# A change to a kernel

A Trainium2 kernel in raw Bass. Each change is traced through the code before it is run; then its result is given, and at the end why.

## The inputs

From the reference program:

~~~python
D_MODEL = 2048
BATCH = 1
SEQ = 256
DEPTH = 2
HEAD_DIM = 128
HEADS_PER_MIXER = D_MODEL // HEAD_DIM // 4
D_MIX = 4 * HEADS_PER_MIXER * HEAD_DIM
Q_BLOCK = 128
GRID_W = 64
NORM_EPS = 1e-6
ROPE_THETA = 10000.0
A_HEADS = HEADS_PER_MIXER
A_HALF = HEAD_DIM // 2
B_HEADS = HEADS_PER_MIXER
B_Q_RANK = 512
B_KV_RANK = 256
B_NOPE = 128
B_ROPE = 64
B_V = HEAD_DIM
C_HEADS = HEADS_PER_MIXER
C_KV_HEADS = C_HEADS // 2
D_HEADS = HEADS_PER_MIXER
D_PATTERNS = ((128, 1), (512, 4), (2048, 16))
D_PAD = max(w // 2 for w, _ in D_PATTERNS)
REL_BUCKETS = 32
REL_MAX_DIST = 1024
REL_HEADS = A_HEADS + D_HEADS
FFN_HIDDEN = -(-(8 * D_MODEL) // (3 * 256)) * 256
A_W = A_HEADS * HEAD_DIM
C_QW = C_HEADS * HEAD_DIM
C_KVW = C_KV_HEADS * HEAD_DIM
D_W = D_HEADS * HEAD_DIM
IN_SIZES = (A_W, A_W, A_W, B_Q_RANK, B_KV_RANK, B_ROPE, C_QW, C_KVW, C_KVW, D_W, D_W, D_W)
IN_COLS = sum(IN_SIZES)
SPLIT_POINTS = tuple(sum(IN_SIZES[:i + 1]) for i in range(len(IN_SIZES) - 1))
def setup_inputs(seed: int = 0) -> dict:
    key = jax.random.key(seed)
    ks = jax.random.split(key, 18)
    f32 = jnp.float32
    def nrm(k, shape, scale):
        return jax.random.normal(k, shape, f32) * scale
    def gain(k, shape):
        return 1.0 + 0.02 * jax.random.normal(k, shape, f32)
    return {
        'x': nrm(ks[0], (BATCH, SEQ, D_MODEL), 1.0),
        'rel_bias': nrm(ks[1], (REL_BUCKETS, REL_HEADS), 0.5),
        'norm_mix_pre': gain(ks[2], (DEPTH, D_MODEL)),
        'norm_mix_post': gain(ks[3], (DEPTH, D_MODEL)),
        'norm_ffn_pre': gain(ks[4], (DEPTH, D_MODEL)),
        'norm_ffn_post': gain(ks[5], (DEPTH, D_MODEL)),
        'w_in': nrm(ks[6], (DEPTH, D_MODEL, IN_COLS), D_MODEL ** -0.5),
        'diff_lambda': nrm(ks[7], (DEPTH, 4, A_HALF), 0.1),
        'diff_subln': gain(ks[8], (DEPTH, HEAD_DIM)),
        'mla_q_norm': gain(ks[9], (DEPTH, B_Q_RANK)),
        'mla_kv_norm': gain(ks[10], (DEPTH, B_KV_RANK)),
        'mla_w_uq': nrm(ks[11], (DEPTH, B_Q_RANK, B_HEADS * (B_NOPE + B_ROPE)), B_Q_RANK ** -0.5),
        'mla_w_ukv': nrm(ks[12], (DEPTH, B_KV_RANK, B_HEADS * (B_NOPE + B_V)), B_KV_RANK ** -0.5),
        'gqa_q_norm': gain(ks[13], (DEPTH, HEAD_DIM)),
        'gqa_k_norm': gain(ks[14], (DEPTH, HEAD_DIM)),
        'w_out': nrm(ks[15], (DEPTH, D_MIX, D_MODEL), D_MIX ** -0.5),
        'w_gate_up': nrm(ks[16], (DEPTH, D_MODEL, 2 * FFN_HIDDEN), D_MODEL ** -0.5),
        'w_down': nrm(ks[17], (DEPTH, FFN_HIDDEN, D_MODEL), FFN_HIDDEN ** -0.5),
    }
def setup_inputs(seed=0):
    import zlib
    import numpy as np
    out = dict(_drawn_inputs(seed))
    spreads = {}
    factors = {'norm_ffn_post': 3.565,
     'diff_subln': 8.936,
     'mla_q_norm': 8.0,
     'mla_kv_norm': 8.0,
     'gqa_q_norm': 8.0,
     'gqa_k_norm': 8.0}
    for name, (base, spread) in spreads.items():
        noise = np.random.default_rng([zlib.crc32(name.encode()), seed]).standard_normal(out[name].shape)
        drawn = base * np.exp(spread * noise) if base else spread * noise
        out[name] = jnp.asarray(drawn.astype(out[name].dtype))
    for name, factor in factors.items():
        out[name] = (out[name] * factor).astype(out[name].dtype)
    return out
~~~

## The kernel

This version passes the check below. Parts that the changes do not touch are left out, as marked.

~~~python
from contextlib import ExitStack
import numpy as np
import concourse.bass as bass
from concourse import mybir
from concourse.alu_op_type import AluOpType as ALU
F32 = mybir.dt.float32
F32R = mybir.dt.float32r
ACT = mybir.ActivationFunctionType
AX_X = mybir.AxisListType.X
P = 128
LAYERS, D, SEQ = 2, 2048, 256
TT = SEQ // P
KT = D // P
HID = 5632
EPS = 1e-6
SLAB = 2048
CH = 512
A_Q, A_K, A_V, B_CQ, B_CKV, B_KPE = 0, 512, 1024, 1536, 2048, 2304
C_Q, C_K, C_V, D_Q, D_K, D_V = 2560, 3072, 3328, 3584, 4096, 4608
PAD_AT, PAD = 2368, 192
IN_COLS = 4928
Q_RANK, KV_RANK, NOPE, ROPE = 512, 256, 128, 64
C_HEADS, C_KV = 4, 2
IN_ORDER = ((B_CQ, 512), (B_CKV, 320), (C_Q, 512), (C_K, 512),
            (A_Q, 512), (A_K, 512), (A_V, 512), (D_Q, 512), (D_K, 512), (D_V, 512))
MLA_SIZE = (2048, 1024, 2048)
GU_CHUNKS, DN_SLABS = 22, 44
def quarter_of(kind, c, j):
    return [(kind, c, 4 * j, 4, CH)]
FRONT = [quarter_of("in", 0, j) for j in range(4)]
FRONT += [[("in", 1, k0, n, IN_ORDER[1][1])] for k0, n in ((0, 6), (6, 6), (12, 4))]
FRONT += [quarter_of("in", c, j) for c in (2, 3) for j in range(4)]
S_MLA = len(FRONT)
FRONT += [[("mla", 0, 0, 4, 512)], [("mla", 1, 0, 4, 256)], [("mla", 2, 4, 2, 512), ("mla", 3, 4, 2, 512)]]
FRONT += [quarter_of("in", c, j) for c in range(4, 10) for j in range(4)]
S_OUT = len(FRONT)
# ... lines 37 to 39 left out
IN_SLABS = 39
S_GU = len(FRONT)
S_DN = S_GU + 4 * GU_CHUNKS
SLABS = S_DN + DN_SLABS
SIZE = [sum(n * width for *_, n, width in pieces) for pieces in FRONT]
ENDS = [("in", c) for c in range(4)] + [("mla", j) for j in range(4)] + [("in", c) for c in range(4, 10)]
ENDS += [("out", c) for c in range(4)]
C_GU = len(ENDS)
C_DN = C_GU + GU_CHUNKS
CHUNKS = C_DN + 4
ORDER = {e: n for n, e in enumerate(ENDS)}
def last_slab(chunk):
    return max(s for s, pieces in enumerate(FRONT) if chunk in [f[:2] for f in pieces])
ENDED = {last_slab(e): e for e in ENDS}
G_FFN, G_CQ, G_CKV, G_SUB, LAM0, ONE_LAM0 = 0, 16, 20, 22, 23, 24
N_COLS = 25
G_CQN, G_CKN = N_COLS, N_COLS + P
N_SMALL = N_COLS + 2 * P
UNITS = [(g, h) for g in "BCAD" for h in range(4)]
NU = len(UNITS)
FIRST = {"B": 39, "C": 51, "A": 63, "D": 80}
START = {FIRST[g] + 3 * h: u for u, (g, h) in enumerate(UNITS)}
SCORE, EXP, TURN, OUT = 1, 2, 4, 5
REL = 2 * SEQ - 1
LATENT_AT = 18
SQ_C_AT = 42
A_SQUARE, A_NORM, A_TURN = 78, 82, (84, 87)
MIX_AT = {"B": 0, "C": 4, "A": 8, "D": 12}
EARLY = 6
def unit(half, step):
    return START.get(half - step)
def build(nc, x_d, w_in, w_mla, w_out, w_gu, w_dn, small_d, gain_d, gqa_d, post_mix, post_ffn, lam_d, rel_d,
          ident_d, rope_d, axial_d, out_d):
    ctx = ExitStack()
    with ctx:
        def sb(name, shape, dt=F32):
            return ctx.enter_context(nc.sbuf_tensor(name, shape, dt))
        def sem(name):
            return ctx.enter_context(nc.semaphore(name))
        ps = ctx.enter_context(nc.psum_tensor("ps", [P, 8, CH], F32))
        rel_rows = nc.dram_tensor("rel_rows", (8, P * REL), F32, kind="Internal").ap()
        x = sb("x", [P, TT, D])
        y = sb("y", [P, TT, D])
        h_hi = sb("h_hi", [P, KT, SEQ], F32R)
        h_lo = sb("h_lo", [P, KT, SEQ], F32R)
        big = sb("big", [P, 44 * SEQ])
        qkv = big[:, 0:TT * 5120].rearrange("p (t n) -> p t n", t=TT)
        hid = big[:, :].rearrange("p (k n) -> p k n", k=44)
        raw = sb("raw", [P, 2, SLAB])
        w_hi = sb("w_hi", [P, 2, SLAB], F32R)
        w_lo = sb("w_lo", [P, 2, SLAB], F32R)
        bias = sb("bias", [P, 8, SEQ + P])
        c_hi = sb("c_hi", [P, 6, SEQ], F32R)
        c_lo = sb("c_lo", [P, 6, SEQ], F32R)
        work = sb("work", [P, 3072])
        qkT = work[:, 0:512]
        PT = work[:, 512:1024]
        prob = work[:, 1024:3072].rearrange("p (b m n) -> p b m n", b=2, m=2)
        gpost = work[:, 1024:3072]
        y_flat = y[:].rearrange("p t n -> p (t n)")
        sg = y_flat[:, 0:1024].rearrange("p (b t n) -> p b t n", b=2, t=TT)
# ... lines 101 to 141 left out
        nmax = sb("nmax", [P, 2, 4])
        esum = sb("esum", [P, 2, 4])
        rsum = sb("rsum", [P, 2, 4])
        rlam = sb("rlam", [P, 2, 2])
        rel_pack = tmp[0:32, 0:512 + 8 + 512]
        oh_s = tmp[0:32, 0:512]
        rel_s = tmp[0:32, 512:520]
        lnc_s = tmp[0:8, 520:1032]
        relrow_s = tmp[0:8, 0:512]
        heads_out = qkv[:, :, C_Q:C_Q + 512].rearrange("p t (h d) -> p h t d", h=4)
        qb = y[:, :, 0:768]
        kvb = y[:, :, 768:1792]
        loaded = [sem("loaded0"), sem("loaded1")]
        hi_done = sem("hi_done")
        lo_done = sem("lo_done")
        used = sem("used")
        acc_free = sem("acc_free")
        x_load = [sem(f"x_load{c}") for c in range(4)]
        i_load, s_load, l_load = sem("i_load"), sem("s_load"), sem("l_load")
        x_ready = sem("x_ready")
        c_load = sem("c_load")
        r_load = sem("r_load")
        rel_mm, rel_sum, rel_out, rel_in = sem("rel_mm"), sem("rel_sum"), sem("rel_out"), sem("rel_in")
        y_g1, y_g0 = sem("y_g1"), sem("y_g0")
        set_up = sem("set_up")
# ... lines 167 to 190 left out
        DVE_OWN, POOL_OWN = 41, 27
        block = ctx.enter_context(nc.Block())
        def heads_hi_lo(k):
            return (c_hi, c_lo) if k < EARLY else (h_hi, h_lo)
        def qkv_of(g, h, t):
            if g == "B":
                q = qb[:, t, h * (NOPE + ROPE):h * (NOPE + ROPE) + NOPE]
                return q, kvb[:, t, h * 2 * P:h * 2 * P + P], kvb[:, t, h * 2 * P + P:(h + 1) * 2 * P]
            q0, k0, v0 = {"A": (A_Q, A_K, A_V), "C": (C_Q, C_K, C_V), "D": (D_Q, D_K, D_V)}[g]
            kv = h // (C_HEADS // C_KV) if g == "C" else h
            return tuple(qkv[:, t, c + n * P:c + (n + 1) * P] for c, n in ((q0, h), (k0, kv), (v0, kv)))
        def scale_of(g):
            return {"A": 64, "B": NOPE + ROPE, "C": P, "D": P}[g] ** -0.5
        def slab_view(buf, slot, kts, cols):
            return buf[:, slot, 0:kts * cols].rearrange("p (k n) -> p k n", k=kts)
        @block.sync
        def _(sp):
            sp.dma_start(x[:, :, 0:CH], x_d[:, :, 0:CH].rearrange("t p n -> p t n")).then_inc(x_load[0], 16)
            sp.dma_start(rel_pack, rel_d).then_inc(r_load, 16)
            sp.dma_start(gain_all[:], gain_d).then_inc(s_load, 16)
            def load(la, s, src, size=SLAB):
                sp.wait_ge(lo_done, la * SLABS + s + 1)
                sp.dma_start(raw[:, s_slot(s), 0:size], src).then_inc(loaded[s_slot(s)], 16)
            def s_slot(s):
                return s % 2 if isinstance(s, int) else s_par[0]
            s_par = [0]
            def stream(la, w, base, count, first, per_layer):
                with sp.Fori(0, count // 2) as i:
                    for par in range(2):
                        s_par[0] = par
                        load(la, i * 2 + (base + par),
                             w[bass.ds(la * per_layer + i * 2 + (first + par), 1)].rearrange("a p n -> (a p) n"))
            with sp.Fori(0, LAYERS) as la:
                stream(la, w_in, 0, 4, 0, IN_SLABS)
                def load_in(s):
                    load(la, s, w_in[bass.ds(la * IN_SLABS + s, 1), :, 0:SIZE[s]].rearrange("a p n -> (a p) n"), SIZE[s])
                for s in range(4, 8):
                    load_in(s)
                stream(la, w_in, 8, 6, 8, IN_SLABS)
                load_in(14)
                at = 0
                for j, size in enumerate(MLA_SIZE):
                    load(la, S_MLA + j, w_mla[bass.ds(la, 1), :, at:at + size].rearrange("a p n -> (a p) n"), size)
                    at += size
                stream(la, w_in, S_MLA + len(MLA_SIZE), 24, S_MLA, IN_SLABS)
                stream(la, w_out, S_OUT, 16, 0, 16)
                stream(la, w_gu, S_GU, 4 * GU_CHUNKS, 0, 4 * GU_CHUNKS)
                stream(la, w_dn, S_DN, DN_SLABS, 0, DN_SLABS)
            for c in range(4):
                sp.wait_ge(x_ready, 4 + LAYERS * 8 - 4 + c + 1)
                sp.dma_start(out_d[:, :, c * CH:(c + 1) * CH].rearrange("t p n -> p t n"),
                             x[:, :, c * CH:(c + 1) * CH]).then_inc(stored, 16)
            sp.wait_ge(stored, 64)
        @block.gpsimd
        def _(pool):
# ... lines 246 to 248 left out
            def link(ins):
                own[0] += 1
                ins.then_inc(pool_own, 1)
                pool.wait_ge(pool_own, layer[0] * POOL_OWN + own[0])
            def rstd(out, mean, var, n):
                link(g.tensor_tensor(var, mean, eps_row[:, 0:n], ALU.add))
                return g.tensor_tensor(out, var, mhalf[:, 0:n], ALU.pow)
            for buf, value in ((mhalf[:], -0.5), (eps_row[:], EPS), (inv_head[:], 1.0 / P),
                               (inv_rank[:, 0:2], 1.0 / Q_RANK), (yss[:, :, 4:5], EPS), (inv_rank[:, 2:4], 1.0 / KV_RANK)):
                g.memset(buf, value).then_inc(set_up, 1)
            pool.wait_ge(set_up, 6)
            def set_gain(at):
                g.tensor_copy(g_mix[:], gain_all[:, at, :].rearrange("p a n -> p (a n)")).then_inc(gain_ok, 1)
            pool.wait_ge(s_load, 16)
            set_gain(slice(LAYERS - 1, LAYERS))
            pool.wait_ge(x_load[0], 16)
            pool.sem_inc(x_ready, 1)
            pool.wait_ge(loaded[0], 16)
            for c in range(1, 4):
                g.dma_start(x[:, :, c * CH:(c + 1) * CH],
                            x_d[:, :, c * CH:(c + 1) * CH].rearrange("t p n -> p t n")).then_inc(x_load[c], 16)
            g.dma_start(rope[:], rope_d).then_inc(c_load, 16)
            g.dma_start(axial[:], axial_d).then_inc(c_load, 16)
            g.dma_start(small_all[:, :, 0:N_COLS], small_d).then_inc(c_load, 16)
            g.dma_start(small_all[:, :, G_CQN:N_SMALL],
                        gqa_d.to_broadcast([P, LAYERS, 2 * P])).then_inc(c_load, 16)
            for c in range(1, 4):
                pool.wait_ge(x_load[c], 16)
                pool.sem_inc(x_ready, 1)
            pool.wait_ge(c_load, 64)
            pool.wait_ge(lam_a, 1)
            g.tensor_tensor(lam_d1[:], lam_e[:, :, 0], lam_e[:, :, 1], ALU.subtract).then_inc(set_up, 1)
            pool.wait_ge(set_up, 7)
            g.tensor_tensor(lam_all[:], lam_d1[:], small_all[:, :, LAM0], ALU.add).then_inc(set_up, 1)
            pool.wait_ge(set_up, 8)
            pool.wait_ge(rel_sum, 1)
            rows = rel_rows.rearrange("h (q r) -> h q r", r=REL)
            for n in range(4):
                g.dma_start(rows[2 * n:2 * n + 2],
                            relrow_s[2 * n:2 * n + 2, 0:REL].unsqueeze(1).to_broadcast([2, P, REL])).then_inc(rel_out, 16)
                pool.wait_ge(rel_out, 16 * n + 16)
            with pool.Fori(0, LAYERS) as la:
                layer[0] = la
                own[0] = 0
                pool.wait_ge(x_ready, la * 8 + 4)
                g.tensor_copy(small[:], small_all[:, bass.ds(la, 1), :].rearrange("p a n -> p (a n)")).then_inc(params, 1)
                link(g.tensor_copy(lam[:], lam_all[:, bass.ds(la, 1)]))
                g.tensor_tensor(gsub[:], small[:, G_SUB:G_SUB + 1], small[:, ONE_LAM0:ONE_LAM0 + 1], ALU.mult).then_inc(params, 1)
                pool.wait_ge(xsq, la * 2 + 1)
                rstd(rs[:], xss[:], xvar[:], TT).then_inc(rs_ok, 1)
                def fetch_bias(n):
                    src = bass.AP(rel_rows.tensor, 2 * n * P * REL + P - 1, [[REL - 1, P], [P * REL, 2], [1, SEQ + P]])
                    g.dma_start(bias[:, 2 * n:2 * n + 2, :], src).then_inc(rel_in, 16)
                fetch_bias(0)
                fetch_bias(1)
                lat = qkv[:, :, B_CQ:B_CQ + 768]
                tl = tmp[:].rearrange("p (t n) -> p t n", t=TT)
                pool.wait_ge(acc_free, la * CHUNKS + ORDER["in", 1] + 3)
                g.tensor_tensor(tl, lat, lat, ALU.mult).then_inc(sq_b, 1)
                pool.wait_ge(ss_b, la + 1)
                link(g.tensor_tensor(bmean[:], bss[:], inv_rank[:], ALU.mult))
                rstd(brs[:], bmean[:], bvar[:], 4).then_inc(brs_ok, 1)
                def rotate(x1, x2, cos, sin, t1, t2, t3, t4, done=None):
                    g.tensor_tensor(t1, x1, cos, ALU.mult)
                    g.tensor_tensor(t2, x2, sin, ALU.mult)
                    g.tensor_tensor(t3, x2, cos, ALU.mult)
                    link(g.tensor_tensor(t4, x1, sin, ALU.mult))
                    g.tensor_tensor(x1, t1, t2, ALU.subtract)
                    link(g.tensor_tensor(x2, t3, t4, ALU.add))
                def parts(shape):
                    n = int(np.prod(shape))
                    return [shaped(tmp[:, i * 384:i * 384 + n], shape) for i in range(4)]
                def shaped(ap, shape):
                    if len(shape) == 2:
                        return ap.rearrange("p (a b) -> p a b", a=shape[0])
                    return ap.rearrange("p (a b c) -> p a b c", a=shape[0], b=shape[1])
# ... lines 325 to 327 left out
                fetch_bias(2)
                pool.wait_ge(acc_free, la * CHUNKS + ORDER["mla", 1] + 3)
                for t in range(TT):
                    qh = qb[:, t, :].rearrange("p (h d) -> p h d", d=NOPE + ROPE)[:, :, NOPE:NOPE + ROPE]
# ... lines 332 to 336 left out
                cqk = qkv[:, :, C_Q:C_Q + 768]
                pool.wait_ge(acc_free, la * CHUNKS + ORDER["in", 3] + 3)
                link(g.tensor_tensor(tl, cqk, cqk, ALU.mult))
                g.sem_inc(sq_c, 1)
                pool.wait_ge(ss_c, la + 1)
                link(g.tensor_tensor(cmean[:], css[:], inv_head[:], ALU.mult))
                link(rstd(crs[:], cmean[:], cvar[:], 12))
# ... lines 344 to 350 left out
                for t in range(TT):
# ... lines 352 to 354 left out
                    rotate(pair[:, :, :, 0, :], pair[:, :, :, 1, :], cos, sin, *parts((6, 2, 32)))
                g.sem_inc(c_ok, 1)
                pool.wait_ge(ao_ss, la + 1)
                link(g.tensor_tensor(amean[:], ass[:], inv_head[:, 0:8], ALU.mult))
                rstd(ars[:], amean[:], avar[:], 8).then_inc(ao_rs, 1)
                pool.wait_ge(y_sum, la * 2 + 1)
                g.tensor_tensor(rsy[:], ysum[:], mhalf[:, 0:TT], ALU.pow).then_inc(rsy_ok, 1)
                pool.wait_ge(xsq, la * 2 + 2)
                rstd(rs[:], xss[:], xvar[:], TT).then_inc(rs_ok, 1)
                set_gain(bass.ds(la, 1))
                pool.wait_ge(y_sum, la * 2 + 2)
                g.tensor_tensor(rsy[:], ysum[:], mhalf[:, 0:TT], ALU.pow).then_inc(rsy_ok, 1)
                if own[0] != POOL_OWN:
                    raise ValueError(f"POOL_OWN = {own[0]}")
        @block.scalar
        def _(act):
            a = nc.scalar
            la_ = [0]
            def hi(s, size=SLAB):
                k, par = s
                act.wait_ge(loaded[par], (la_[0] * (SLABS // 2) + k) * 16 + 16)
                act.wait_ge(used, (la_[0] * (SLABS // 2) + k) * 2 + (par + 1))
                a.activation(w_hi[:, par, 0:size], raw[:, par, 0:size], ACT.Copy).then_inc(hi_done, 1)
            def hx(n):
                gain = g_mix if n == 0 else small[:, G_FFN:G_FFN + KT]
                for b in range(8):
                    if n == 0 and b in (1, 2):
                        hi((0, b - 1))
                    act.wait_ge(hx_tr, (la_[0] * 2 + n) * 8 + b + 1)
                    for kk in range(2):
                        k = 2 * b + kk
                        last = a.activation(h_hi[:, k, :], ps[:, 4 + b % 4, kk * SEQ:(kk + 1) * SEQ],
                                            ACT.Copy, scale=gain[:, k:k + 1])
                    last.then_inc(hx_hi, 1)
                hi((1, 0) if n == 0 else (S_GU // 2 + 1, 0))
                act.wait_ge(x_ready, la_[0] * 8 + (4 * n + 4))
                if n == 1:
                    act.dma_start(gpost, post_ffn[bass.ds(la_[0], 1), :].to_broadcast([P, D])).then_inc(post_load, 16)
                for t in range(TT):
                    last = a.activation(y[:, t, :], x[:, t, :], ACT.Square, scale=D ** -0.5,
                                        accum_out=xss[:, t:t + 1])
                last.then_inc(xsq, 1)
            def y_squares(end, banks, quarter, before, between=None):
                act.wait_ge(*end)
                act.wait_ge(y_sq, before * 2)
                for t in range(TT):
                    if t == 1:
                        act.wait_ge(y_g1, before)
                    a.activation(tmp[:, t * CH:(t + 1) * CH], ps[:, banks + t, :], ACT.Square, scale=D ** -0.5,
                                 accum_out=yss[:, t, quarter]).then_inc(y_sq, 1)
                    if t == 0 and between:
                        between()
            def front_hi(s):
                hi((s // 2, s % 2), SIZE[s] if s < S_GU else SLAB)
            def take(chunk):
                la, (kind, c), bank = la_[0], chunk, 2 * (ORDER[chunk] % 2)
                if kind == "out":
                    y_squares((used, la * SLABS + (last_slab(chunk) + 3)), bank, slice(c, c + 1), la * 8 + (c + 1))
                    return
                if chunk == ("in", 0):
# ... lines 415 to 419 left out
                else:
                    act.wait_ge(used, la * SLABS + (last_slab(chunk) + 3))
                for t in range(TT):
                    if kind == "in":
# ... lines 424 to 432 left out
            def attend(half, late):
                la = la_[0]
                if not late:
# ... lines 436 to 444 left out
                    if (i := unit(half, TURN)) is not None:
                        act.wait_ge(pt_done, la * NU + (i + 1))
                        a.activation(PT, ps[:, 6 + 1, :], ACT.Copy).then_inc(pt_out, 1)
                        if i == NU - 1:
                            act.dma_start(gpost, post_mix[bass.ds(la, 1), :].to_broadcast([P, D])).then_inc(post_load, 16)
                    if half == LATENT_AT:
                        act.wait_ge(params, la * 2 + 1)
# ... lines 452 to 459 left out
                if half == 2 * S_OUT:
                    act.wait_ge(used, la * SLABS + (S_OUT + 2))
                    act.wait_ge(o_out, la * NU + 8)
                    a.activation(h_hi[:, EARLY:8, :].rearrange("p h (t d) -> p h t d", t=TT),
                                 heads_out[:, 2:4], ACT.Copy).then_inc(mix_hi, 1)
                if (i := unit(half, EXP)) is not None:
                    g, h = UNITS[i]
# ... lines 467 to 475 left out
                if (i := unit(half, OUT)) is not None:
# ... lines 477 to 480 left out
                    if k < EARLY or g == "D":
                        a.activation(heads_hi_lo(k)[0][:, k, :], o, ACT.Copy).then_inc(o_hi, 1)
                    else:
                        dst = qkv[:, :, A_Q + h * P:A_Q + (h + 1) * P] if g == "A" else heads_out[:, h]
                        a.activation(dst, o.rearrange("p (t d) -> p t d", t=TT), ACT.Copy).then_inc(o_out, 1)
                if half in A_TURN:
                    b = A_TURN.index(half)
# ... lines 488 to 490 left out
                    a.activation(h_hi[:, k:k + 2, :].rearrange("p k n -> p (k n)"), ps[:, 4, :],
                                 ACT.Copy, scale=gsub[:]).then_inc(ao_hi, 1)
            act.dma_start(ident[:], ident_d).then_inc(i_load, 16)
            act.dma_start(lam_in[:].rearrange("p l f d -> p (l f d)"),
# ... lines 495 to 498 left out
            with act.Fori(0, LAYERS) as la:
# ... lines 500 to 518 left out
                def gu_chunk(n, par, turn):
# ... lines 520 to 531 left out
                    if not at_end:
                        hi((k + 2, 1))
                    act.wait_ge(used, la * SLABS + n * 4 + (S_GU + 6))
                    for t in range(TT):
                        last = a.activation(sg[:, par, t, :], ps[:, 2 * par + t, 0:256], ACT.Silu,
# ... lines 537 to 540 left out
                def turned(n, par):
                    act.wait_ge(ht_tr, la * GU_CHUNKS + n + 1)
                    dst = big[:, bass.ds(n * 512, 512)]
                    a.activation(dst, ps[:, 4 + par, :], ACT.Copy).then_inc(ht_out, 1)
                def hid_hi(j, par):
                    src = big[:, bass.ds(j * 512, 512)]
                    a.activation(c_hi[:, 2 * par:2 * par + 2, :].rearrange("p k n -> p (k n)"), src,
                                 ACT.Copy).then_inc(hid_hi_ok, 1)
                gu_chunk(0, 0, False)
                with act.Fori(0, 10) as i:
# ... lines 551 to 554 left out
                def dn(k, par):
                    act.wait_ge(used, (la * (SLABS // 2) + (S_DN // 2) + k) * 2 + (par + 1))
                act.wait_ge(ht_out, la * GU_CHUNKS + (GU_CHUNKS + 2))
                for half in range(2):
# ... lines 559 to 563 left out
                    def second_half(par):
                        dn(11, par)
                        hid_hi(par, par)
                        hi((S_DN // 2 + 11, par))
                    if half == 0:
                        second_half(0)
                    for q in range(2):
                        y_squares((dn_first, la * 2 + (half + 1)) if q == 0 else (used, la * SLABS + (S_DN + 22 * half + 24)),
                                  4 * half + 2 * q, slice(2 * half + q, 2 * half + q + 1), la * 8 + (5 + 2 * half + q),
                                  (lambda: second_half(1)) if half == 0 and q == 1 else None)
        @block.tensor
        def _(pe):
            t_ = nc.tensor
            la_ = [0]
            def split_product(out, k, t, w, wl, first, last, hh=h_hi, hl=h_lo):
                cols = slice(t * P, (t + 1) * P)
                t_.matmul(out, hh[:, k, cols], w, start=first, stop=False)
                t_.matmul(out, hh[:, k, cols], wl, start=False, stop=False)
                return t_.matmul(out, hl[:, k, cols], w, start=False, stop=last)
            def slab_ready(k, par):
                pe.wait_ge(lo_done, (la_[0] * (SLABS // 2) + k) * 2 + (par + 3))
            def chunk(k, c, par, middle=None, first=False):
                pe.wait_ge(acc_free, c + 1)
                for j in range(4):
                    slab_ready(k + j // 2, j % 2)
                    for kk in range(4):
                        kt = 4 * j + kk
                        if first and j == 0 and kk >= 1:
                            hx(1, kk)
                        if first and kk % 2 == 0:
                            pe.wait_ge(hx_lo, la_[0] * 16 + (8 + 2 * j + kk // 2 + 1))
                        for t in range(TT):
                            last = split_product(ps[:, 2 * par + t, :], kt, t,
                                                 slab_view(w_hi, j % 2, 4, CH)[:, kk, :],
                                                 slab_view(w_lo, j % 2, 4, CH)[:, kk, :],
                                                 kt == 0, kt == KT - 1)
                    last.then_inc(used, 1)
                    if j == 1 and middle:
                        middle()
            def turn(out, src):
                return t_.transpose(out, src, ident[:])
            def hx(n, pair):
                pe.wait_ge(x_ready, la_[0] * 8 + (4 * n + pair + 1))
                for b in (2 * pair, 2 * pair + 1):
                    if b >= 4:
                        pe.wait_ge(hx_lo, (la_[0] * 2 + n) * 8 + b - 3)
                    for kk in range(2):
                        for t in range(TT):
                            k = 2 * b + kk
                            last = turn(ps[:, 4 + b % 4, kk * SEQ + t * P:kk * SEQ + (t + 1) * P],
                                        x[:, t, k * P:(k + 1) * P])
                    last.then_inc(hx_tr, 1)
# ... lines 616 to 619 left out
            with pe.Fori(0, LAYERS) as la:
                la_[0] = la
                hx(0, 0)
                def transposes(i):
# ... lines 624 to 647 left out
                def scores(i):
                    g, h = UNITS[i]
                    pe.wait_ge(t_out, la * NU + i + 1)
                    for m in range(2 if g == "A" else 1):
                        rows = slice(64 * m, 64 * m + 64) if g == "A" else slice(0, P)
                        for t in range(TT):
                            out = ps[:, 5 + m, t * SEQ:(t + 1) * SEQ]
                            last = t_.matmul(out, qkT[rows, t * P:(t + 1) * P], qkT[rows, SEQ:2 * SEQ],
                                             start=True, stop=g != "B")
                            if g == "B":
                                last = t_.matmul(out, qrT[:, t * P:(t + 1) * P], kpeT[:], start=False, stop=True)
                    last.then_inc(s_done, 1)
                def prob_transposes(i):
                    pe.wait_ge(p_ok, la * NU + i + 1)
                    if i >= 1:
                        pe.wait_ge(o_out, la * NU + i)
                    for kt in range(TT):
                        for t in range(TT):
                            last = turn(ps[:, 7, kt * SEQ + t * P:kt * SEQ + (t + 1) * P],
                                        prob[:, i % 2, 0, t * SEQ + kt * P:t * SEQ + (kt + 1) * P])
                    last.then_inc(pt_done, 1)
# ... lines 669 to 684 left out
                def steps(half):
                    for step, do in ((TURN, prob_transposes), (SCORE, scores), (0, transposes), (OUT, outputs)):
                        if (i := unit(half, step)) is not None:
                            do(i)
                    if half in A_TURN:
                        b = A_TURN.index(half)
                        pe.wait_ge(ao_n, la + 1)
                        i = max(START[f] for f in START if f <= half)
                        pe.wait_ge(t_out, la * NU + (i + 1))
                        if b == 1:
                            pe.wait_ge(ao_lo, la * 2 + 1)
                        for kk in range(2):
                            for t in range(TT):
                                last = turn(ps[:, 4, kk * SEQ + t * P:kk * SEQ + (t + 1) * P],
                                            qkv[:, t, A_Q + (2 * b + kk) * P:A_Q + (2 * b + kk + 1) * P])
                        last.then_inc(ao_tr, 1)
                    if half == LATENT_AT:
                        pe.wait_ge(acc_free, la * CHUNKS + (ORDER["in", 1] + 3))
                        for b in range(3):
                            for kk in range(2):
                                for t in range(TT):
                                    k = 2 * b + kk
                                    last = turn(ps[:, 4 + b, kk * SEQ + t * P:kk * SEQ + (t + 1) * P],
                                                qkv[:, t, B_CQ + k * P:B_CQ + (k + 1) * P])
                            last.then_inc(ct_tr, 1)
                for s, pieces in enumerate(FRONT):
                    steps(2 * s)
                    tiles = [(f, kk) for f in pieces for kk in range(f[3])]
                    slab_ready(s // 2, s % 2)
                    at = 0
                    for place, ((kind, c, k0, kts, n), kk) in enumerate(tiles):
                        order, k = ORDER[kind, c], k0 + kk
                        begins, ends = (kk == 0, kk == kts - 1) if kind == "mla" else (k == 0, k == KT - 1)
                        if begins:
                            pe.wait_ge(acc_free, la * CHUNKS + (order + 1))
                        if place == len(tiles) // 2:
                            steps(2 * s + 1)
                        if s == 0 and kk >= 1:
                            hx(0, kk)
                        if (kind, c) == ("in", 0) and kk % 2 == 0:
                            pe.wait_ge(hx_lo, la * 16 + (k // 2 + 1))
                        if (kind, c, kk) == ("mla", 0, 0):
                            pe.wait_ge(ct_lo, la * 3 + 3)
                        if kind == "out" and c < 2:
                            if k == 0:
                                pe.wait_ge(o_out, la * NU + EARLY)
                            if k == EARLY:
                                pe.wait_ge(mix_lo, la + 1)
                            if k == MIX_AT["A"]:
                                pe.wait_ge(ao_lo, la * 2 + 2)
# ... lines 735 to 737 left out
                        for t in range(TT):
                            last = split_product(ps[:, 2 * (order % 2) + t, 0:n], k, t,
                                                 w_hi[:, s % 2, at:at + n], w_lo[:, s % 2, at:at + n],
                                                 begins, ends, hh, hl)
                        at += n
                        if (kind, c) == ("mla", 2) and ends:
                            last.then_inc(mla_mid, 1)
                    last.then_inc(used, 1)
                hx(1, 0)
                def hid_turn(n, par):
                    pe.wait_ge(acc_free, la * CHUNKS + n + (C_GU + 3))
                    pe.wait_ge(ht_out, la * GU_CHUNKS + n + 1)
                    for kk in range(2):
                        for t in range(TT):
                            last = turn(ps[:, 4 + par, kk * SEQ + t * P:kk * SEQ + (t + 1) * P],
                                        act_tile[:, par, t, kk * P:(kk + 1) * P])
                    last.then_inc(ht_tr, 1)
                def gu_chunk(n, par, turned):
                    middle = (lambda: hid_turn(n - 1, 1 - par)) if turned else None
                    chunk(n * 2 + S_GU // 2, la * CHUNKS + n + C_GU, par, middle, first=isinstance(n, int) and n == 0)
                gu_chunk(0, 0, False)
                with pe.Fori(0, 10) as i:
                    gu_chunk(i * 2 + 1, 1, True)
                    gu_chunk(i * 2 + 2, 0, True)
                gu_chunk(21, 1, True)
                def dn_quarter(par, half, q, first, last):
                    for kk in range(2):
                        for t in range(TT):
                            w = slab_view(w_hi, par, 2, 1024)[:, kk, q * CH:(q + 1) * CH]
                            wl = slab_view(w_lo, par, 2, 1024)[:, kk, q * CH:(q + 1) * CH]
                            mm = split_product(ps[:, 4 * half + 2 * q + t, :], 2 * par + kk, t, w, wl,
                                               first and kk == 0, last and kk == 1, c_hi, c_lo)
                    return mm
                def dn_slab(k, par, half, first, last):
                    slab_ready(k, par)
                    pe.wait_ge(hid_lo_ok, la * DN_SLABS + (k - S_DN // 2) * 2 + (par + 1))
                    for q in range(2):
                        if first and half == 0:
                            pe.wait_ge(acc_free, la * CHUNKS + (C_DN + 1 + q))
                        mm = dn_quarter(par, half, q, first, last)
                        if last and q == 0:
                            mm.then_inc(dn_first, 1)
                    mm.then_inc(used, 1)
                for half in range(2):
                    k = S_DN // 2 + 11 * half
                    if half == 1:
                        pe.wait_ge(ht_out, la * GU_CHUNKS + (GU_CHUNKS + 2))
# ... lines 785 to 792 left out
                    dn_slab(k + 10, 1, half, False, True)
        @block.vector
        def _(dve):
            v = nc.vector
            la_ = [0]
            own = [0]
            def link(ins):
                own[0] += 1
                ins.then_inc(dve_own, 1)
                dve.wait_ge(dve_own, la_[0] * DVE_OWN + own[0])
            def lo(s, size=SLAB):
                k, par = s
                dve.wait_ge(hi_done, (la_[0] * (SLABS // 2) + k) * 2 + (par + 1))
                v.tensor_tensor(w_lo[:, par, 0:size], raw[:, par, 0:size], w_hi[:, par, 0:size].bitcast(F32),
                                ALU.subtract).then_inc(lo_done, 1)
            def hx_b(n, b):
                gain = g_mix if n == 0 else small[:, G_FFN:G_FFN + KT]
                dve.wait_ge(hx_hi, (la_[0] * 2 + n) * 8 + (b + 1))
                for kk in range(2):
                    k = 2 * b + kk
                    last = v.scalar_tensor_tensor(h_lo[:, k, :], ps[:, 4 + b % 4, kk * SEQ:(kk + 1) * SEQ],
                                                  gain[:, k:k + 1], h_hi[:, k, :].bitcast(F32),
                                                  ALU.mult, ALU.subtract)
                last.then_inc(hx_lo, 1)
            def y_gain(end, sq, bank, cols, n, between=None):
                dve.wait_ge(post_load, la_[0] * 32 + (16 + 16 * n))
                dve.wait_ge(*end)
                v.tensor_tensor(y[:, 1, cols], ps[:, bank + 1, :], gpost[:, cols], ALU.mult).then_inc(y_g1, 1)
                dve.wait_ge(y_sq, sq * 2 - 1)
                v.tensor_tensor(y[:, 0, cols], ps[:, bank, :], gpost[:, cols], ALU.mult).then_inc(y_g0, 1)
                if between:
                    between()
                dve.wait_ge(y_g0, sq - 1)
                dve.wait_ge(y_sq, sq * 2)
                dve.sem_inc(acc_free, 1)
            def x_update(n):
                v.tensor_reduce(ysum[:], yss[:], AX_X, ALU.add).then_inc(y_sum, 1)
                dve.wait_ge(rsy_ok, la_[0] * 2 + n + 1)
                dve.wait_ge(acc_free, la_[0] * CHUNKS + (C_GU + 2 if n == 0 else CHUNKS + 2))
                if n == 1:
                    for c in range(4):
# ... lines 834 to 842 left out
                hx_b(1, 3)
                quarter(3)
                for b in range(4, 8):
                    hx_b(1, b)
            def quarter(c):
                cols = slice(c * CH, (c + 1) * CH)
                for t in range(TT):
                    last = v.scalar_tensor_tensor(x[:, t, cols], y[:, t, cols], rsy[:, t:t + 1], x[:, t, cols],
                                                  ALU.mult, ALU.add)
                last.then_inc(x_ready, 1)
            def front_lo(s):
                lo((s // 2, s % 2), SIZE[s] if s < S_GU else SLAB)
            dve.sem_inc(lo_done, 2)
            dve.sem_inc(used, 2)
            dve.sem_inc(acc_free, 2)
            dve.sem_inc(ht_out, 2)
            dve.sem_inc(y_sq, 2)
            dve.wait_ge(l_load, 16)
            for la in range(LAYERS):
                for f in range(2):
                    last = v.tensor_tensor(lam_prod[:, 2 * la + f, :], lam_in[:, la, 2 * f, :],
                                           lam_in[:, la, 2 * f + 1, :], ALU.mult)
            last.then_inc(lam_v, 1)
            dve.wait_ge(lam_v, 1)
            v.tensor_reduce(lam_e[:].rearrange("p l f -> p (l f)"), lam_prod[:], AX_X, ALU.add).then_inc(lam_v, 1)
            dve.wait_ge(rel_mm, 1)
            v.tensor_tensor(relrow_s, ps[0:8, 0, :], lnc_s, ALU.add).then_inc(rel_sum, 1)
            with dve.Fori(0, LAYERS) as la:
                la_[0] = la
                own[0] = 0
                dve.wait_ge(gain_ok, la + 1)
# ... lines 874 to 879 left out
                def softmax_max(i):
# ... lines 881 to 883 left out
                    if g in "AD":
# ... lines 885 to 887 left out
                        for m in range(maps):
                            for t in range(TT):
                                cols = slice(t * SEQ, (t + 1) * SEQ)
                                at = (1 - t) * P
                                last = v.scalar_tensor_tensor(prob[:, b, m, cols], ps[:, 5 + m, cols], scale_of(g),
# ... lines 893 to 928 left out
                def attend(half, late):
# ... lines 930 to 945 left out
                    if 0 <= k < EARLY or k >= MIX_AT["D"]:
# ... lines 947 to 949 left out
                        v.tensor_tensor(hl[:, k, :], ps[:, 7, 0:SEQ], hh[:, k, :].bitcast(F32),
                                        ALU.subtract).then_inc(o_out, 1)
                    if half == LATENT_AT:
                        dve.wait_ge(params, la * 2 + 1)
# ... lines 954 to 986 left out
                    if half in A_TURN:
# ... lines 988 to 990 left out
                        v.scalar_tensor_tensor(h_lo[:, k:k + 2, :].rearrange("p k n -> p (k n)"), ps[:, 4, :], gsub[:],
                                               h_hi[:, k:k + 2, :].rearrange("p k n -> p (k n)").bitcast(F32),
                                               ALU.mult, ALU.subtract).then_inc(ao_lo, 1)
                def out_gain(c):
                    y_gain((used, la * SLABS + (last_slab(("out", c)) + 3)), la * 8 + (c + 2), 2 * (ORDER["out", c] % 2), slice(c * CH, (c + 1) * CH), 0)
# ... lines 996 to 1006 left out
                def hid_lo(j, par, count):
                    dve.wait_ge(hid_hi_ok, count)
                    src = big[:, bass.ds(j * 512, 512)]
                    hh = c_hi[:, 2 * par:2 * par + 2, :].rearrange("p k n -> p (k n)").bitcast(F32)
                    v.tensor_tensor(c_lo[:, 2 * par:2 * par + 2, :].rearrange("p k n -> p (k n)"), src, hh,
                                    ALU.subtract).then_inc(hid_lo_ok, 1)
                base = la * 44
                def gu_chunk(n, par, at_end=False):
# ... lines 1015 to 1040 left out
                    def second_half(par):
                        hid_lo(par, par, base + 22 + par + 1)
                        lo((S_DN // 2 + 11, par))
# ... lines 1044 to 1067 left out
    def angles(p, dim):
        inv = (np.float32(10000.0) ** (-np.arange(0, dim, 2, dtype=np.float32) / np.float32(dim))).astype(np.float32)
        ang = (p.astype(np.float32)[:, None] * inv[None, :]).astype(np.float32).astype(np.float64)
        return np.stack([np.cos(ang), np.sin(ang)]).astype(np.float32)
# ... lines 1072 to 1076 left out
def lay_out(v):
    L = LAYERS
# ... lines 1079 to 1083 left out
    w_in = slabs(w, 10)[:, [at // CH for at, _ in IN_ORDER]]
# ... lines 1085 to 1089 left out
    w_in = np.concatenate([w_in[:, 0], packed, w_in[:, 2:].reshape(L, 32, P, SLAB)], 1).reshape(L * IN_SLABS, P, SLAB)
# ... lines 1091 to 1114 left out
def kernel(**inputs):
    import concourse.bacc as bacc
    from concourse.bass_utils import run_bass_kernel_spmd
    nc = bacc.Bacc("TRN2", target_bir_lowering=False, num_devices=1)
    arrays = lay_out({n: np.asarray(m) for n, m in inputs.items()})
    args = {n: nc.dram_tensor(n, m.shape, mybir.dt.from_np(m.dtype), kind="ExternalInput").ap()
            for n, m in arrays.items()}
    out = nc.dram_tensor("out_d", (TT, P, D), F32, kind="ExternalOutput").ap()
    build(nc, out_d=out, **args)
    r = run_bass_kernel_spmd(nc, [arrays], core_ids=[0])
    return r.results[0]["out_d"].reshape(1, SEQ, D)
~~~

## The check

Each version is built for the chip and then run in the instruction-level simulator with its race detector on. The run must end, and the outputs must be finite and agree with the reference within bounds. A version can fail by a data race, a semaphore race, a deadlock, NaN or inf, wrong values, a read of memory that it has not written, or a refusal by the build. The simulator fills memory that was never written with NaN and refuses most reads of bytes that still belong to an earlier tile. The race detector takes semaphore waits and drains, with what follows from them, as order. Queue order serves between TensorE's matmuls and transposes, except in the row-tile case below; on another engine it does not order a compute instruction's write after an earlier compute instruction's read, whatever the distance. It also counts as data races, when nothing orders them, two engines on one PSUM bank and 32-partition quadrant, reads included; two matmuls from different row tiles of one tiling mode into one bank and quadrant; and two Pool instructions in which different Q7 cores both read or both write the same 16 partitions, the cores being counted from each operand's start partition. A wait on an engine's compute instruction covers its earlier compute instructions. Most reads of SBUF or PSUM bytes last written under another tensor's name are refused, padding included.

## Change 1, to the kernel above

~~~diff
--- before.py
+++ after.py
@@ -151,7 +151,7 @@
         heads_out = qkv[:, :, C_Q:C_Q + 512].rearrange("p t (h d) -> p h t d", h=4)
         qb = y[:, :, 0:768]
         kvb = y[:, :, 768:1792]
-        loaded = [sem("loaded0"), sem("loaded1")]
+        loaded = [[sem(f"loaded{slot}{part}") for part in "ab"] for slot in range(2)]
         hi_done = sem("hi_done")
         lo_done = sem("lo_done")
         used = sem("used")
@@ -208,9 +208,13 @@
             sp.dma_start(x[:, :, 0:CH], x_d[:, :, 0:CH].rearrange("t p n -> p t n")).then_inc(x_load[0], 16)
             sp.dma_start(rel_pack, rel_d).then_inc(r_load, 16)
             sp.dma_start(gain_all[:], gain_d).then_inc(s_load, 16)
-            def load(la, s, src, size=SLAB):
-                sp.wait_ge(lo_done, la * SLABS + s + 1)
-                sp.dma_start(raw[:, s_slot(s), 0:size], src).then_inc(loaded[s_slot(s)], 16)
+            def load(la, s, w, index, size=SLAB, at=0):
+                for part in range(2):
+                    sp.wait_ge(lo_done, la * (2 * SLABS) + s * 2 + (part + 1))
+                    a, b = part * (size // 2), (part + 1) * (size // 2)
+                    sp.dma_start(raw[:, s_slot(s), a:b],
+                                 w[bass.ds(index, 1), :, at + a:at + b].rearrange("a p n -> (a p) n")
+                                 ).then_inc(loaded[s_slot(s)][part], 16)
             def s_slot(s):
                 return s % 2 if isinstance(s, int) else s_par[0]
             s_par = [0]
@@ -218,19 +222,18 @@
                 with sp.Fori(0, count // 2) as i:
                     for par in range(2):
                         s_par[0] = par
-                        load(la, i * 2 + (base + par),
-                             w[bass.ds(la * per_layer + i * 2 + (first + par), 1)].rearrange("a p n -> (a p) n"))
+                        load(la, i * 2 + (base + par), w, la * per_layer + i * 2 + (first + par))
             with sp.Fori(0, LAYERS) as la:
                 stream(la, w_in, 0, 4, 0, IN_SLABS)
                 def load_in(s):
-                    load(la, s, w_in[bass.ds(la * IN_SLABS + s, 1), :, 0:SIZE[s]].rearrange("a p n -> (a p) n"), SIZE[s])
+                    load(la, s, w_in, la * IN_SLABS + s, SIZE[s])
                 for s in range(4, 8):
                     load_in(s)
                 stream(la, w_in, 8, 6, 8, IN_SLABS)
                 load_in(14)
                 at = 0
                 for j, size in enumerate(MLA_SIZE):
-                    load(la, S_MLA + j, w_mla[bass.ds(la, 1), :, at:at + size].rearrange("a p n -> (a p) n"), size)
+                    load(la, S_MLA + j, w_mla, la, size, at)
                     at += size
                 stream(la, w_in, S_MLA + len(MLA_SIZE), 24, S_MLA, IN_SLABS)
                 stream(la, w_out, S_OUT, 16, 0, 16)
@@ -263,7 +266,7 @@
             set_gain(slice(LAYERS - 1, LAYERS))
             pool.wait_ge(x_load[0], 16)
             pool.sem_inc(x_ready, 1)
-            pool.wait_ge(loaded[0], 16)
+            pool.wait_ge(loaded[0][1], 16)
             for c in range(1, 4):
                 g.dma_start(x[:, :, c * CH:(c + 1) * CH],
                             x_d[:, :, c * CH:(c + 1) * CH].rearrange("t p n -> p t n")).then_inc(x_load[c], 16)
@@ -372,9 +375,11 @@
             la_ = [0]
             def hi(s, size=SLAB):
                 k, par = s
-                act.wait_ge(loaded[par], (la_[0] * (SLABS // 2) + k) * 16 + 16)
                 act.wait_ge(used, (la_[0] * (SLABS // 2) + k) * 2 + (par + 1))
-                a.activation(w_hi[:, par, 0:size], raw[:, par, 0:size], ACT.Copy).then_inc(hi_done, 1)
+                for part in range(2):
+                    half = slice(part * (size // 2), (part + 1) * (size // 2))
+                    act.wait_ge(loaded[par][part], (la_[0] * (SLABS // 2) + k) * 16 + 16)
+                    a.activation(w_hi[:, par, half], raw[:, par, half], ACT.Copy).then_inc(hi_done, 1)
             def hx(n):
                 gain = g_mix if n == 0 else small[:, G_FFN:G_FFN + KT]
                 for b in range(8):
@@ -580,14 +585,15 @@
                 t_.matmul(out, hh[:, k, cols], w, start=first, stop=False)
                 t_.matmul(out, hh[:, k, cols], wl, start=False, stop=False)
                 return t_.matmul(out, hl[:, k, cols], w, start=False, stop=last)
-            def slab_ready(k, par):
-                pe.wait_ge(lo_done, (la_[0] * (SLABS // 2) + k) * 2 + (par + 3))
+            def slab_ready(k, par, part):
+                pe.wait_ge(lo_done, (la_[0] * (SLABS // 2) + k) * 4 + (2 * par + part + 5))
             def chunk(k, c, par, middle=None, first=False):
                 pe.wait_ge(acc_free, c + 1)
                 for j in range(4):
-                    slab_ready(k + j // 2, j % 2)
                     for kk in range(4):
                         kt = 4 * j + kk
+                        if kk % 2 == 0:
+                            slab_ready(k + j // 2, j % 2, kk // 2)
                         if first and j == 0 and kk >= 1:
                             hx(1, kk)
                         if first and kk % 2 == 0:
@@ -710,15 +716,17 @@
                 for s, pieces in enumerate(FRONT):
                     steps(2 * s)
                     tiles = [(f, kk) for f in pieces for kk in range(f[3])]
-                    slab_ready(s // 2, s % 2)
                     at = 0
                     for place, ((kind, c, k0, kts, n), kk) in enumerate(tiles):
                         order, k = ORDER[kind, c], k0 + kk
                         begins, ends = (kk == 0, kk == kts - 1) if kind == "mla" else (k == 0, k == KT - 1)
                         if begins:
                             pe.wait_ge(acc_free, la * CHUNKS + (order + 1))
+                        if place == 0:
+                            slab_ready(s // 2, s % 2, 0)
                         if place == len(tiles) // 2:
                             steps(2 * s + 1)
+                            slab_ready(s // 2, s % 2, 1)
                         if s == 0 and kk >= 1:
                             hx(0, kk)
                         if (kind, c) == ("in", 0) and kk % 2 == 0:
@@ -769,7 +777,7 @@
                                                first and kk == 0, last and kk == 1, c_hi, c_lo)
                     return mm
                 def dn_slab(k, par, half, first, last):
-                    slab_ready(k, par)
+                    slab_ready(k, par, 1)
                     pe.wait_ge(hid_lo_ok, la * DN_SLABS + (k - S_DN // 2) * 2 + (par + 1))
                     for q in range(2):
                         if first and half == 0:
@@ -802,9 +810,11 @@
                 dve.wait_ge(dve_own, la_[0] * DVE_OWN + own[0])
             def lo(s, size=SLAB):
                 k, par = s
-                dve.wait_ge(hi_done, (la_[0] * (SLABS // 2) + k) * 2 + (par + 1))
-                v.tensor_tensor(w_lo[:, par, 0:size], raw[:, par, 0:size], w_hi[:, par, 0:size].bitcast(F32),
-                                ALU.subtract).then_inc(lo_done, 1)
+                for part in range(2):
+                    half = slice(part * (size // 2), (part + 1) * (size // 2))
+                    dve.wait_ge(hi_done, (la_[0] * (SLABS // 2) + k) * 4 + (2 * par + part + 1))
+                    v.tensor_tensor(w_lo[:, par, half], raw[:, par, half], w_hi[:, par, half].bitcast(F32),
+                                    ALU.subtract).then_inc(lo_done, 1)
             def hx_b(n, b):
                 gain = g_mix if n == 0 else small[:, G_FFN:G_FFN + KT]
                 dve.wait_ge(hx_hi, (la_[0] * 2 + n) * 8 + (b + 1))
@@ -852,7 +862,7 @@
                 last.then_inc(x_ready, 1)
             def front_lo(s):
                 lo((s // 2, s % 2), SIZE[s] if s < S_GU else SLAB)
-            dve.sem_inc(lo_done, 2)
+            dve.sem_inc(lo_done, 4)
             dve.sem_inc(used, 2)
             dve.sem_inc(acc_free, 2)
             dve.sem_inc(ht_out, 2)
~~~

### Trace

Step 1. The hunks in order.
- `loaded` becomes four semaphores, slot by part.
- `load` issues two DMAs per slab into raw[0:size//2] and raw[size//2:size], each behind its own `lo_done` wait. The callers pass tensor, index, size and `at`.
- Pool's early wait moves to `loaded[0][1]`.
- `hi` makes two activations per slab, so `hi_done` rises by 2.
- `slab_ready` gains a part. `chunk` calls it at kk 0 and 2, and the FRONT loop calls it at place 0 and at the middle. `dn_slab` asks for part 1.
- `lo` makes two subtractions, so `lo_done` rises by 2.
- The initial `lo_done` increment goes from 2 to 4.

Step 2. Slab numbers. FRONT holds 4 + 3 + 8 = 15 slabs (S_MLA = 15), then 3 to 18, then 24 to 42 = S_OUT. `stream(la, w_out, S_OUT, 16, ...)` fits S_GU = 58. S_DN = 58 + 88 = 146 and SLABS = 190, so SLABS // 2 = 95. The widths are 2048 except for these:
- s=4 has 6*320 = 1920.
- s=5 has 1920.
- s=6 has 4*320 = 1280.
- s=16 has 4*256 = 1024.

Step 3. Do the PE counts match? After `lo` of slab s, part p, `lo_done` is 4 + 2s + p + 1 = 2s + p + 5. `slab_ready` waits (la*95 + k)*4 + 2*par + part + 5, and 4k + 2par = 2s. For s=0, part 0, that is 5. For s=57, part 1, it is 120. For s=189, part 1, it is 384 = 4 + 380. Layer 1 starts at 385. The counts agree.

Step 4. Do the `hi_done` counts match? `lo` waits (la*95+k)*4 + 2par + part + 1, which is 2s + part + 1. ACT has posted exactly that after slab s, part p: 1 for the first and 380 for the last of layer 0. Each `loaded[par][part]` gets one DMA of 16 per slab of that slot and is waited at (la*95+k)*16+16. These close. Two DMAs never share one of these semaphores in flight, because the next DMA on it waits for the previous slab's matching part to have passed `lo`, which needed that landing.

Step 5. Does each tile lie inside the part that PE waited for? With full slabs of four 512-wide tiles, part 0 is 0:1024, tiles 0 and 1, and the middle is place 2. For s=4, there are 6 tiles, the middle is place 3 and at = 960 = 1920//2. For s=6, there are 4 tiles, the middle is place 2 and at = 640. For s=16, at = 512. For s=17, two mla2 tiles fill 0:1024 and mla3 starts at 1024. In `chunk`, `kk // 2` gives part 0 for kk 0 and 1, and part 1 for kk 2 and 3. `dn_slab` waits for part 1, and part 0 is earlier on the DVE. The reads are covered.

Step 6. Can w_hi or w_lo be overwritten early? `hi` still waits `used` at (la*95+k)*2+par+1 before either part. That shows PE finished slab s-2, for which it had waited both `lo` parts. The whole old slab is therefore finished with, whatever its half boundary. `lo` follows through `hi_done`. This closes on `act.wait_ge(used, ...)`.

Step 7. Can raw be overwritten early? The SP wait is `la * (2 * SLABS) + s * 2 + (part + 1)`. Slab s-2, part p, leaves `lo_done` at 2(s-2) + p + 5 = 2s + p + 1, so the wait for part p shows only that `lo` of part p of slab s-2 is done. It is enough only if the new part's bytes touch none of the old slab's parts after p.
- s=2, part 0: 0:1024 over the old 0:1024. Fine.
- s=4 after s=2: part 0 is 0:960, inside 0:1024. Part 1 follows part 1. Fine.
- s=6 after s=4: part 0 is 0:640, inside 0:960. Fine.
- s=7 after s=5: the old halves are 0:960 and 960:1920, and the new part 0 is 0:1024. Columns 960:1024 belong to part 1 of slab 5.
- s=8 after s=6: the old halves are 0:640 and 640:1280, and the new part 0 is 0:1024. Columns 640:1024 belong to part 1 of slab 6.
- s=18 after s=16: the old halves are 0:512 and 512:1024, and the new part 0 covers all of part 1.

Step 8. Does anything else order the s=7 case? SP's wait for s=7, part 0, is `lo_done` >= 15. That value is reached by `lo` of slab 5, part 0, which itself needs only `hi_done` >= 11, ACT's part 0 of slab 5. The still open accesses to raw[:, 1, 960:1024] are three:
- the DMA of slab 5, part 1;
- ACT's `a.activation(w_hi[:, par, half], raw[:, par, half], ...)` for part 1;
- DVE's `v.tensor_tensor(w_lo..., raw[:, par, half], ...)` for part 1, which posts 16.

SP's earlier waits are lower: s=6, part 1, asks for 14. SP never waits on `loaded` or `hi_done`. The two DMAs sit on one queue, but the Trainium skill's DMA page says that two DMAs through the same engine are not ordered, and that only the completion semaphore gives order. The new DMA thus has no order after the ACT and DVE reads of part 1.

Step 9. The s=8 case in numbers: SP waits for 17, given by `lo` of slab 6, part 0. `lo` of slab 6, part 1, gives 18 and reads raw[:, 0, 640:1280], while the DMA writes 0:1024. The overlap is 384 columns. The old code waited for the whole slab, so a differing half boundary did not matter there. The fault stands on every schedule as a missing order, whatever the timing.

Step 10. Remaining places. Pool's `loaded[0][1]` >= 16 is met by slab 0, part 1. Each new DMA slice has the same shape on both sides, for example w_mla at 2048 + 0:512 for s=16, part 0. Moving `slab_ready` behind `acc_free` on PE adds no dependency cycle: DVE's `lo` and ACT's `hi` wait only on `used` of slab s-2 and on loads. The callers of `hi` and `lo` in left-out lines keep their signatures, and their positions cannot be seen.

Step 11. Weighing. Counts, PE coverage and w_hi/w_lo reuse hold. What fails is raw reuse where a narrow slab precedes a wider one in its slot, first met at slab 7, part 0, in layer 0. The detector should report the DMA write against slab 5's part 1 accesses. Wrong values could follow only if the timing is bad, so they rank below. The forecast is a data race on raw.

Verdict before the run: it fails with a data race (chance of passing: 3 in 100).

### Result

The version failed with a data race.

~~~text
RaceCondition: Single-core race (core 0)
WRITE(raw) without proper synchronization with prior op READ(raw) which is DVE instruction #34, but this WRITE is only synchronized with DVE instructions through #33. The current op is SDMA packets on HWDGE queue of SP (qSPDynamicHW) engines 0,1,2,3,4,5,6,7,8,9,10,11,12,13,14,15 (#17 on engine 0).
Prior Instruction I-6015 : DVE TensorTensor wait:S[hi_done]>=R[DVE_tmp_6012] out=[dt.float32r@w_lo_set+3008:[[4096, 128], [1, 960]]] in=[dt.float32@raw_set+3008:[[4096, 128], [1, 960]], dt.float32@w_hi_set+3008:[[4096, 128], [1, 960]]] op=AluOpType.subtract  update:S[lo_done]++1
Current Instruction I-186 :  SP DMACopy out=[dt.float32@raw_set+2048:[[4096, 128], [1, 1024]], R64[SP_bcreg0_lo:SP_bcreg0_hi]] in=[dt.float32@w_in_set:R[SP_tmp_184][[2048, 128], [1, 1024]], R64[SP_bcreg0_lo:SP_bcreg0_hi]] queue=qSPDynamicHW mode=Copy oob_is_err=True cce_op=AluOpType.bypass single_packet=False ant_dge_precooked=True  update:S[loaded1a]+=16
~~~

## Trying a fix

Step 7 found this, and step 8 the missing order. DVE #34, I-6015, reads `raw_set+3008`, 960 wide: slab 5, part 1. I-186 writes `raw_set+2048`, 1024 wide, for `loaded1a`: slab 7, part 0. Slabs 7, 8 and 18 each need `lo` of both old parts first.

~~~diff
--- before.py
+++ after.py
@@ -229,5 +229,8 @@
                     load(la, s, w_in, la * IN_SLABS + s, SIZE[s])
                 for s in range(4, 8):
+                    if s == 7:
+                        sp.wait_ge(lo_done, la * (2 * SLABS) + (s * 2 + 2))
                     load_in(s)
+                sp.wait_ge(lo_done, la * (2 * SLABS) + (8 * 2 + 2))
                 stream(la, w_in, 8, 6, 8, IN_SLABS)
                 load_in(14)
@@ -236,4 +239,5 @@
                     load(la, S_MLA + j, w_mla, la, size, at)
                     at += size
+                sp.wait_ge(lo_done, la * (2 * SLABS) + ((S_MLA + len(MLA_SIZE)) * 2 + 2))
                 stream(la, w_in, S_MLA + len(MLA_SIZE), 24, S_MLA, IN_SLABS)
                 stream(la, w_out, S_OUT, 16, 0, 16)
~~~

The added waits ask for 16, 18 and 38, reached by `lo` part 1 of slabs 5, 6 and 16, so each wider part 0 follows every old access. Other transitions keep their half waits. Those `lo` calls need no slab later than their own, so no cycle arises. The waits change no count. What remains is a second fault behind the first, likely only in left-out users of `lo_done` or `hi_done`; a pass is expected. Chance of passing: 88 in 100.

The patched version passed the check.

The pass confirms that the three waits remove the reported race; the patched version was not run on a chip. It does not prove the hunks for slabs 8 and 18 singly. The patch cures the fault with order that the bytes need. It gives up the half-slab overlap at those three loads, where part 0 now waits for `lo` of both old parts. The no-cycle claim rested partly on left-out `lo` calls and was a guess, though the check found no deadlock.

## Why change 1 failed

The deciding rule comes from the check: a DMA write needs order after an earlier read of the same bytes by an engine, and that order must come from semaphore waits or drains, with what follows from them. Before the change these lines were protected because `lo` raised `lo_done` once per slab, after reading the whole slab, so differing widths did not matter.

A chip could be harmed too. The Trainium skill's overview calls unsynchronised concurrent access a real hazard, and nothing in the failing version stops new bytes landing before old ones are read. Actual corruption depends on timing and was not run.

The trace in hindsight. The forecast was right, and by the real cause. Steps 7 and 8 decided it, and their recounted values hold.

Step 10 is false in "DVE's `lo` and ACT's `hi` wait only on `used` of slab s-2 and on loads": `lo` waits directly on `hi_done`, and both also queue behind left-out work. So its no-cycle claim rested partly on unseen lines. The patched version keeps those waits, adds three on SP and passed, which settles that doubt and the counts for the simulator. The message shows only the slab 7 pair. The overlaps at slabs 8 and 18 follow from the code, and the patched version orders them too.

To carry over. When a buffer slot is split into parts with one wait each, and part boundaries depend on the transfer size, compare each new part's byte range with the previous occupant's parts at every change of size, not only the semaphore counts.
